# Two transformer layers: MoBA then MLA attention, each with gated convolutional FFN

A Trainium2 kernel in Tile, and a series of changes to it. Each change is traced through the code, then its result is given.

The kernel streams its weights from HBM in units of several pieces; `Stream` loads each unit into one of three `raw` slots and splits every piece into a high and a low F32R part in one of three `whi`/`wlo` pairs. The work is a list of quanta, one weight piece each, and every quantum multiplies its piece on TensorE into PSUM as high-high, high-low and low-high products. Norms, rotations, softmax steps, transposes and FFN elementwise work are planned beside the quanta, mostly with `at(q, ...)`, and run on ScalarE, VectorE, GpSimd and, for transposes and small products, TensorE. Under `tc.manual_schedule()` the loop over the quanta emits, for each quantum, the split, the matmuls and then that quantum's side list (quanta selected by `late` split last), and this order of emission decides which write a read sees. The framework derives the semaphores from the tile accesses, and tiles of one tag take turns in a fixed number of slots.

## The inputs

The reference program's inputs, by name, type and shape:

~~~text
x: float32 [1, 256, 2048]
attn_norm: float32 [2, 2048]
ffn_norm: float32 [2, 2048]
moba_wq: float32 [1, 2048, 2048]
moba_wk: float32 [1, 2048, 2048]
moba_wv: float32 [1, 2048, 2048]
moba_gq: float32 [1, 128]
moba_gk: float32 [1, 128]
moba_wo: float32 [1, 2048, 2048]
mla_wq_a: float32 [1, 2048, 512]
mla_g_qa: float32 [1, 512]
mla_wq_b: float32 [1, 512, 3072]
mla_wkv_a: float32 [1, 2048, 576]
mla_g_kva: float32 [1, 512]
mla_wkv_b: float32 [1, 512, 4096]
mla_g_qn: float32 [1, 128]
mla_g_kn: float32 [1, 128]
mla_g_qr: float32 [1, 64]
mla_g_kr: float32 [1, 64]
mla_wo: float32 [1, 2048, 2048]
swa_wq: float32 [0, 2048, 2048]
swa_wk: float32 [0, 2048, 256]
swa_wv: float32 [0, 2048, 256]
swa_gq: float32 [0, 64]
swa_gk: float32 [0, 64]
swa_sinks: float32 [0, 32]
swa_wo: float32 [0, 2048, 2048]
diff_wq: float32 [0, 2048, 2048]
diff_wk: float32 [0, 2048, 2048]
diff_wv: float32 [0, 2048, 2048]
diff_gq: float32 [0, 128]
diff_gk: float32 [0, 128]
diff_lq1: float32 [0, 128]
diff_lk1: float32 [0, 128]
diff_lq2: float32 [0, 128]
diff_lk2: float32 [0, 128]
diff_g_sub: float32 [0, 256]
diff_wo: float32 [0, 2048, 2048]
ffn_w_gate: float32 [2, 2048, 5632]
ffn_w_up: float32 [2, 2048, 5632]
ffn_conv_w: float32 [2, 3, 5632]
ffn_conv_b: float32 [2, 5632]
ffn_w_down: float32 [2, 5632, 2048]
~~~

## The kernel

This version passes the check below. Parts that the changes do not touch are left out, as marked.

~~~python
import math
from contextlib import ExitStack
import numpy as np
import concourse.bass as bass
import concourse.tile as tile
from concourse import mybir
from concourse._compat import with_exitstack
F32 = mybir.dt.float32
F32R = mybir.dt.float32r
BF16 = mybir.dt.bfloat16
AF = mybir.ActivationFunctionType
ALU = mybir.AluOpType
PSUM = bass.MemoryType.PSUM
P = 128
S = 256
D = 2048
NT = S // P
KD = D // P
H = 16
DFF = 5632
NF = DFF // P
EPS = 1e-6
NEG = -1e30
MOBA_SCALE = 128 ** -0.5
MLA_SCALE = 192 ** -0.5
KVN = 288
C_AN, C_FN, C_GQA, C_GKVA, C_GQN, C_GKN, C_CW = 0, 32, 64, 68, 72, 73, 74
C_CB = C_CW + 6 * NF
C_END = C_CB + 2 * NF
T_MC, T_MS, T_LC, T_LS = 0, 64, 128, 256
T_END = 384
G_Q, G_K, G_QR, G_KR = 0, 128, 256, 320
G_END = 384
AHEAD_UNITS = 3
PAIRS = 3
AHEAD_PIECES = 4
BY_PIECE = 5
WO_OPEN = 8
def halves(o):
    return o.rearrange("p (t s) -> p t s", t=2)
def woven(o):
    return o.rearrange("p t s -> p s t")
def unwoven(o):
    return o.rearrange("p (s t) -> p t s", t=2)
MLA_WEIGHTS = {"k": "mla_wkn", "q": "mla_wqn", "v": "mla_wv", "r": "mla_wqr"}
MLA_ORDER = [
# ... lines 47 to 49 left out
class Stream:
    def __init__(self, nc, raw_pool, part_pool, units, by_two):
        self.by_two = by_two
        self.nc, self.raw_pool, self.part_pool = nc, raw_pool, part_pool
        self.units = units
        self.pieces = [(u, i, n) for u, (_, k, n) in enumerate(units) for i in range(k)]
        self.raw, self.parts = {}, {}
        self.loaded = self.split_to = 0
    def load(self, upto):
        while self.loaded < min(upto, len(self.units)):
            u = self.loaded
            src, k, n = self.units[u]
            t = self.raw_pool.tile([P, 4 * 512], F32, name="raw")
            step = n if u < BY_PIECE else k * n
            for c in range(0, k * n, step):
                self.nc.sync.dma_start(t[:, c : c + step], src[:, c : c + step])
            self.raw[u] = t
            self.loaded += 1
    def begin(self, load_x):
        ends = (2, 2, 3, 4, 6, 6, 8, 8, 10, 10, 13, 16)
        load_x(0, 1)
        at = 1
        for u in range(AHEAD_UNITS):
            src, k, n = self.units[u]
            self.raw[u] = t = self.raw_pool.tile([P, 4 * 512], F32, name="raw")
            for i in range(k):
                queue = self.nc.scalar if u == i == 0 else self.nc.sync
                queue.dma_start(t[:, i * n : (i + 1) * n], src[:, i * n : (i + 1) * n])
                end = ends[u * k + i]
                if end > at:
                    load_x(at, end)
                    at = end
        self.loaded = AHEAD_UNITS
    def split(self, upto):
        while self.split_to < min(upto, len(self.pieces)):
            i = self.split_to
            u, j, n = self.pieces[i]
            self.load(u + AHEAD_UNITS)
            k = 2 if i % 2 == 0 and self.by_two(i) else 1
            if i % 2 == 0:
                self.pair = [
                    self.part_pool.tile([P, 2 * 512], F32R, name=name) for name in ("whi", "wlo")
                ]
            w = self.raw[u][:, j * n : (j + k) * n]
            hi, lo = (t[:, i % 2 * 512 : (i % 2 + k) * 512] for t in self.pair)
            if n < 512:
                w = w.rearrange("p (c s) -> p c s", s=n // 2)
                hi, lo = (t.rearrange("p (c s) -> p c s", s=256)[:, :, : n // 2] for t in (hi, lo))
            if i == 0:
                self.nc.vector.tensor_copy(hi, w)
            else:
                self.nc.scalar.copy(hi, w)
            self.nc.vector.tensor_tensor(lo, w, hi.bitcast(F32), op=ALU.subtract)
            for m in range(k):
                c = (i + m) % 2 * 512
                self.parts[i + m] = (*(t[:, c : c + 512] for t in self.pair), n)
            self.split_to += k
    def take(self, i):
        return self.parts.pop(i)
@with_exitstack
def trunk(ctx: ExitStack, tc: tile.TileContext, a, out):
    nc = tc.nc
    const = ctx.enter_context(tc.tile_pool(name="const", bufs=1))
    keep = ctx.enter_context(tc.tile_pool(name="keep", bufs=1))
    raw_pool = ctx.enter_context(tc.tile_pool(name="raw", bufs=AHEAD_UNITS))
    part_pool = ctx.enter_context(tc.tile_pool(name="parts", bufs=PAIRS))
    small = ctx.enter_context(tc.tile_pool(name="small", bufs=4))
    ps_acc = ctx.enter_context(tc.tile_pool(name="ps_acc", bufs=4, space=PSUM))
    ps_tp = ctx.enter_context(tc.tile_pool(name="ps_tp", bufs=2, space=PSUM))
    ps_sc = ctx.enter_context(tc.tile_pool(name="ps_sc", bufs=2, space=PSUM))
    ctx.enter_context(tc.manual_schedule())
    mm = nc.tensor.matmul
    def units_of(name, n=512):
        w = a[name]
        return [(w[u], w.shape[2] // n, n) for u in range(w.shape[0])]
    def grouped(name, per, g):
        return units_of(name)[g * per : (g + 1) * per]
    units = []
    for g in range(4):
# ... lines 129 to 137 left out
    units += units_of("mla_wo")
    units += units_of("ffn_gu1")
    units += units_of("ffn_down1")
    assert len(units) == 370
    def by_two(i):
        return 24 <= i < 4 * 48 or 4 * 196 <= i < 4 * 222
    def late(i):
        return 4 * 196 + 32 <= i < 4 * 222
    ws = Stream(nc, raw_pool, part_pool, units, by_two)
    att = ExitStack()
    att_pool = att.enter_context(tc.tile_pool(name="att", bufs=2))
    xT = keep.tile([P, KD, S], F32, name="xT")
    par = const.tile([P, C_END], F32, name="par")
    ones = const.tile([P, 1], F32, name="ones")
    nc.gpsimd.memset(ones, 1.0)
    zeros = const.tile([P, 512], BF16, name="zeros")
    nc.vector.memset(zeros, 0.0)
    idle = ps_sc.tile([P, 512], F32, name="sc")
    for _ in range(10):
        mm(idle, zeros[:, :P], zeros, start=True, stop=True)
    warm = const.tile([P, 1], F32, name="warm")
    nc.scalar.activation(warm, ones, AF.Square)
    nc.sync.dma_start(par[:, :C_CW], a["par"][:, :C_CW])
    ws.begin(lambda j0, j1: nc.sync.dma_start(xT[:, j0:j1, :], a["xT"][:, j0:j1, :]))
    tab = const.tile([P, T_END], F32, name="tab")
    gains = const.tile([P, G_END], F32, name="gains")
    head_gain = const.tile([P, 2], F32, name="head_gain")
    turned_tab = att_pool.tile([P, 2, 2 * NT, 32], F32, name="turned_tab", bufs=1)
    def load_gain(name, off):
        src = a[name]
        n = src.shape[1]
        nc.sync.dma_start(
            gains[:, off : off + n],
            bass.AP(tensor=src.tensor, offset=src.offset, ap=[[0, P], [1, n]]),
        )
    def load_moba():
        nc.sync.dma_start(tab[:, :T_LC], a["tab"][:, :T_LC])
        for i, (name, off) in enumerate((("moba_gq", G_Q), ("moba_gk", G_K))):
            load_gain(name, off)
            src = a[name]
            nc.sync.dma_start(
                head_gain[:, i : i + 1],
                bass.AP(tensor=src.tensor, offset=src.offset, ap=[[1, P], [1, 1]]),
            )
    def load_rest():
        nc.sync.dma_start(par[:, C_CW:], a["par"][:, C_CW:])
        nc.sync.dma_start(tab[:, T_LC:], a["tab"][:, T_LC:])
        load_gain("mla_g_qr", G_QR)
        load_gain("mla_g_kr", G_KR)
    def gained(dst, c, sn, rot, off):
        g = gains[:, off : off + rot]
        hf = rot // 2
        def over(s):
            return s[:, None, :].to_broadcast([P, NT, s.shape[1]])
        tc_ = tab[:, c : c + NT * rot].rearrange("p (t r) -> p t r", t=NT)
        ts_ = tab[:, sn : sn + NT * rot].rearrange("p (t r) -> p t r", t=NT)
        nc.vector.tensor_tensor(dst[:, :NT], tc_, over(g), op=ALU.mult)
        nc.vector.tensor_tensor(dst[:, NT:, :hf], ts_[:, :, :hf], over(g[:, hf:]), op=ALU.mult)
        nc.vector.tensor_tensor(dst[:, NT:, hf:], ts_[:, :, hf:], over(g[:, :hf]), op=ALU.mult)
    def moba_gains():
        nc.gpsimd.memset(head_gain[:32, :], 1.0)
        for i, off in enumerate((G_Q, G_K)):
            gained(turned_tab[:, i], T_MC, T_MS, 32, off)
    ident = const.tile([P, P], F32, name="ident")
    nc.gpsimd.memset(ident, 0.0)
# ... lines 203 to 206 left out
    mhalf = const.tile([P, 16], F32, name="mhalf")
    nc.gpsimd.memset(mhalf, -0.5)
    mask = const.tile([P, 3 * P], F32, name="mask")
    nc.gpsimd.memset(mask, 0.0)
    for c in (0, 2):
        nc.gpsimd.affine_select(
            out=mask[:, c * P : (c + 1) * P], in_=mask[:, c * P : (c + 1) * P],
            compare_op=ALU.is_ge, fill=NEG, base=0, pattern=[[-1, P]], channel_multiplier=1,
        )
    def table_for(f):
        nc.scalar.activation(warm, ones, f)
    quanta = []
    side, ahead = {}, {}
    def at(q, f, *args):
        side.setdefault(q, []).append((f, args))
    def first(q, f, *args):
        ahead.setdefault(q, []).append((f, args))
    def add(f, *args):
        quanta.append((f, args))
        return len(quanta) - 1
    def tok_major(state, lhs, kt, k_last, t_hi, t_lo, n):
        if kt == 0:
            state["acc"] = [ps_acc.tile([P, 512], F32, name="acc") for _ in range(NT)]
        src = lhs()
        def product(t, part):
            w = halves(t_lo if part == 1 else t_hi)[:, :, : n // 2]
            mm(
                state["acc"][t][:, :n], src[:, kt, t, int(part == 2)], woven(w),
                start=kt == 0 and part == 0, stop=kt == k_last and part == 2,
            )
        if state.get("first") and kt == 0:
            order = [(t, part) for part in range(3) for t in range(NT)]
        else:
            order = [(t, part) for t in range(NT) for part in range(3)]
        for t, part in order:
            product(t, part)
    def open_bank(state):
        state["acc"] = ps_acc.tile([P, 512], F32, name="acc")
# ... lines 245 to 272 left out
    class Norm:
        def __init__(self, gain_col, spread):
            self.gain_col, self.spread = gain_col, spread
            self.h, self.sq, self.kept = None, {}, None
        def high(self, j):
            if self.h is None:
                t = keep.tile([P, KD * 2 * S], F32R, name="h")
                self.h = t.rearrange("p (k t a s) -> p k t a s", k=KD, t=NT, a=2)
            g = par[:, self.gain_col + j : self.gain_col + j + 1]
            nc.scalar.activation(self.h[:, j, :, 0], halves(xT[:, j, :]), AF.Copy, scale=g)
        def low(self, j):
            g = par[:, self.gain_col + j : self.gain_col + j + 1]
            hi, lo = self.h[:, j, :, 0], self.h[:, j, :, 1]
            nc.vector.scalar_tensor_tensor(
                lo, halves(xT[:, j, :]), g, hi.bitcast(F32), op0=ALU.mult, op1=ALU.subtract
            )
        def scaled(self, j):
            self.high(j)
            self.low(j)
        def square(self, j):
            if j == 0:
                self.acc = small.tile([P, S], F32, name="nacc", bufs=1)
                nc.scalar.activation(self.acc, xT[:, j, :], AF.Square)
            else:
                self.sq[j] = small.tile([P, S], F32, name="nsq", bufs=3)
                nc.scalar.activation(self.sq[j], xT[:, j, :], AF.Square)
        def total(self, j):
            if j:
                nc.vector.tensor_tensor(self.acc, self.acc, self.sq.pop(j), op=ALU.add)
        def squares4(self, i):
            t = att_pool.tile([P, 4, S], F32, name=f"sq4{min(i, 1)}", bufs=1)
            nc.scalar.activation(t, xT[:, 4 * i : 4 * i + 4, :], AF.Square)
            if i == 0:
                self.acc4 = t
            self.sq4 = t
        def total4(self, i):
# ... lines 309 to 311 left out
            self.acc = small.tile([P, S], F32, name="nacc", bufs=1)
# ... lines 313 to 316 left out
        def plan(self, q, j):
            at(q, self.high, j)
            at(q, self.square, j)
            at(q + 1, self.low, j)
            at(q + 1, self.total, j)
        def now(self, j):
            self.high(j)
            self.square(j)
            self.low(j)
            self.total(j)
        def sums(self):
            self.rstd = column_rstd(self.acc, 1.0 / D, self.kept)
        def rows(self):
            self.rstd_b = spread_rows(self.rstd) if self.spread else None
    def column_rstd(acc, inv_n, kept=None):
        st = ps_tp.tile([P, 512], F32, name="tp")
        for t in range(NT):
            mm(st[:, t : t + 1], acc[:, t * P : (t + 1) * P], ones, start=True, stop=True)
        ms = small.tile([P, NT], F32, name="ms")
        nc.vector.tensor_scalar(ms, st[:, :NT], inv_n, EPS, op0=ALU.mult, op1=ALU.add)
        r = small.tile([P, NT], F32, name="rstd")
        nc.gpsimd.tensor_tensor(r, ms, mhalf[:, :NT], op=ALU.pow)
        if kept is not None:
            for f, o in kept:
                nc.vector.tensor_scalar(o, ms, EPS / (f * f), None, op0=ALU.mult)
        return r
    def spread_rows(r):
        pb = ps_tp.tile([P, 512], F32, name="tp")
        for t in range(NT):
            nc.tensor.transpose(
                pb[:, t * P : (t + 1) * P], r[:, t : t + 1].to_broadcast([P, P]), ident
            )
        rb = small.tile([P, S], F32, name="rstd_b", bufs=1)
        nc.scalar.copy(rb, pb[:, :S])
        return rb
    def residual(state, j, half):
        x = halves(xT[:, j, :])
        for i in range(2) if half is None else (half,):
            acc = unwoven(state["acc"][:, i * S : (i + 1) * S])
            nc.vector.tensor_tensor(x, x, acc, op=ALU.add)
    def store(j):
        nc.sync.dma_start(out[:, j, :], xT[:, j, :])
    class Heads:
        def __init__(self, state, n_heads, dh, tabs, scale, gain, factor=1.0, eps=None):
            self.eps, self.bufs = eps, 3 if eps is None else 2
            self.state, self.n, self.dh = state, n_heads, dh
            self.tabs, self.scale, self.gain, self.factor = tabs, scale, gain, factor
        def evac(self):
            n, dh = self.n, self.dh
            if dh == P:
                self.x = att_pool.tile([P, NT, n, dh], F32, name="qk", bufs=self.bufs)
            else:
                x = env["room"][:, 28:32].rearrange("p k s -> p (k s)")
                self.x = x.rearrange("p (t n d) -> p t n d", t=NT, n=n)
            for t in range(NT):
                dst = halves(self.x[:, t].rearrange("p n d -> p (n d)"))
                src = unwoven(self.state["acc"][t][:, : n * dh])
                if self.scale is None:
                    nc.scalar.copy(dst, src)
                else:
                    nc.scalar.activation(dst, src, AF.Copy, scale=self.scale()[:, t : t + 1])
        def squares(self):
            self.sq = att_pool.tile([P, NT * self.n, self.dh], F32, name="sq", tag="ro1", bufs=1)
            nc.scalar.activation(self.sq, self.x.rearrange("p t n d -> p (t n) d"), AF.Square)
        def squared(self):
            n = NT * self.n
            self.ms = small.tile([P, 16], F32, name="hms")[:, :n]
            nc.vector.tensor_reduce(
                out=self.ms, in_=self.sq, op=ALU.add, axis=mybir.AxisListType.X
            )
        def sums(self):
            n = NT * self.n
            f = self.factor
            if self.eps is None:
                nc.vector.tensor_scalar(
                    self.ms, self.ms, 1.0 / (self.dh * f * f), EPS / (f * f),
                    op0=ALU.mult, op1=ALU.add,
                )
# ... lines 395 to 401 left out
            self.r = small.tile([P, 16], F32, name="hr" if self.dh == P else "rr")[:, :n]
            nc.gpsimd.tensor_tensor(self.r, self.ms, mhalf[:, :n], op=ALU.pow)
        def inverse(self):
            n = NT * self.n
            self.inv = small.tile([P, 16], F32, name="hinv", bufs=2)[:, :n]
            nc.vector.reciprocal(self.inv, self.r)
        def over(self, other, i0):
            r = self.r.rearrange("p (t n) -> p t n", t=NT)
            o = other.inv.rearrange("p (t n) -> p t n", t=NT)[:, :, i0 : i0 + self.n]
            nc.vector.tensor_tensor(r, r, o, op=ALU.mult)
        def scaled(self):
            n = NT * self.n
            x = self.x.rearrange("p t n d -> p (t n) d")
            nc.vector.tensor_tensor(
                x, x, self.r[:, :, None].to_broadcast([P, n, self.dh]), op=ALU.mult
            )
        def rotate(self, stage):
# ... lines 419 to 423 left out
            def over(s):
                return s[:, :, None, :].to_broadcast([P, NT, n, s.shape[2]])
            ct, st = tab_[:, :NT], tab_[:, NT:]
            if stage == 0:
                self.rot_parts = [
                    att_pool.tile([P, NT, n, rot], F32, name=name, bufs=1) for name in ("ro1", "ro2")
# ... lines 430 to 441 left out
        def turned(self, pair, i0):
            tp = ps_tp.tile([P, 512], F32, name="tp")
# ... lines 444 to 450 left out
            pair["tp"] = tp
        def turned_out(self, dst, tp, i0):
            o = dst[:, i0 : i0 + 2, :].rearrange("p a s -> p (a s)")
            nc.scalar.activation(o, tp, AF.Copy, scale=self.gain())
    def three(o, w_hi, w_lo, m_hi, m_lo, start, stop):
        mm(o, w_hi, m_hi, start=start, stop=False)
        mm(o, w_hi, m_lo, start=False, stop=False)
        mm(o, w_lo, m_hi, start=False, stop=stop)
    class Head:
        def __init__(self, h, qT, kT, v, i, oT, scale, rope=None, parts=False):
            self.h, self.qT, self.kT, self.v, self.i = h, qT, kT, v, i
            self.oT, self.scale, self.rope, self.parts = oT, scale, rope, parts
        def factor(self):
            heads, i = self.scale
            return heads().r.rearrange("p (t n) -> p t n", t=NT)[:, :, i]
        def scores(self):
            sc = ps_sc.tile([P, 512], F32, name="sc")
# ... lines 468 to 479 left out
        def biased(self):
            self.s = att_pool.tile([P, 3 * P], F32, name="s", bufs=3)
            self.st = small.tile([P, 8], F32, name="sst")
# ... lines 483 to 490 left out
            )
        def exps(self):
            for c, n, k in ((0, P, 0), (P, S, 1)):
                nc.scalar.activation(
                    self.s[:, c : c + n], self.s[:, c : c + n], AF.Exp,
                    bias=self.st[:, 2 + k : 3 + k], scale=self.factor()[:, k : k + 1],
                    accum_out=self.st[:, 4 + k : 5 + k],
                )
        def normal(self):
            nc.vector.reciprocal(self.st[:, 6:8], self.st[:, 4:6])
            for c, n, k in ((0, P, 0), (P, S, 1)):
                nc.vector.tensor_scalar(
                    self.s[:, c : c + n], self.s[:, c : c + n], self.st[:, 6 + k : 7 + k], None,
                    op0=ALU.mult,
                )
        def turn(self):
            tp = ps_tp.tile([P, 512], F32, name="tp")
            for c in range(3):
                nc.tensor.transpose(tp[:, c * P : (c + 1) * P], self.s[:, c * P : (c + 1) * P], ident)
            self.tp = tp
        def turned(self):
            if not self.parts:
                self.pT = att_pool.tile([P, 3 * P], F32, name="pT", bufs=2)
                nc.scalar.copy(self.pT, self.tp[:, : 3 * P])
                return
            self.pT = att_pool.tile([P, 2, S], F32R, name="pT", bufs=2)
            self.pT1 = att_pool.tile([P, P], F32, name="pT1", bufs=2)
# ... lines 518 to 521 left out
        def values(self):
            o = ps_sc.tile([P, 512], F32, name="sc")
# ... lines 524 to 532 left out
            self.o = o
        def parted(self):
            oT = self.oT()
            hi, lo = oT[:, self.h, :, 0], oT[:, self.h, :, 1]
            o = halves(self.o[:, :S])
            nc.scalar.copy(hi, o)
            nc.vector.tensor_tensor(lo, o, hi.bitcast(F32), op=ALU.subtract)
        def plan(self, q, q_values):
            at(q, self.scores)
            at(q + 1, self.biased)
            at(q + 2, self.exps)
            at(q + 3, self.normal)
            at(q + 6, self.turn)
            at(q + 7, self.turned)
            at(q_values, self.values)
            at(q_values + 1, self.parted)
    n1 = Norm(C_AN, False)
    env = {}
    def moba_tiles(g):
        if g == 0:
            env["oT"] = att_pool.tile([P, H, NT, 2, P], F32R, name="oT", bufs=1)
        env["qT", g] = (
            att_pool.tile([P, 4, P], F32, name="q0", bufs=1),
            att_pool.tile([P, 2, 4, P], F32R, name="q1", bufs=1),
        )
        env["kT", g] = (
            att_pool.tile([P, 4, P], F32, name="k0", bufs=1),
            att_pool.tile([P, 2, 4, S], F32R, name="k", bufs=1),
        )
        env["v", g] = (
            att_pool.tile([P, 2, 512], F32R, name="v"), att_pool.tile([P, 512], F32, name="v1"),
        )
    def whole(o, src, gain):
        if gain is None:
            nc.scalar.copy(o, src)
        else:
            nc.scalar.activation(o, src, AF.Copy, scale=gain)
    def low_part(hi, lo, src, gain):
        if gain is None:
            nc.vector.tensor_tensor(lo, src, hi.bitcast(F32), op=ALU.subtract)
        else:
            nc.vector.scalar_tensor_tensor(
                lo, src, gain, hi.bitcast(F32), op0=ALU.mult, op1=ALU.subtract
            )
    def in_parts(hi, lo, src, gain):
        whole(hi, src, gain)
        low_part(hi, lo, src, gain)
    def queries_out(dst, tp, i0, gain):
        q0, q1 = dst
        src = tp.rearrange("p (a t s) -> p a t s", a=2, t=NT)
        hi, lo = q1[:, 0, i0 : i0 + 2], q1[:, 1, i0 : i0 + 2]
        whole(hi, src[:, :, 1], gain)
        whole(q0[:, i0 : i0 + 2], src[:, :, 0], gain)
        low_part(hi, lo, src[:, :, 1], gain)
    def keys_out(dst, tp, i0, gain):
        k0, k = dst
        src = tp.rearrange("p (a s) -> p a s", a=2)
        hi, lo = k[:, 0, i0 : i0 + 2], k[:, 1, i0 : i0 + 2]
        whole(hi, src, gain)
        whole(k0[:, i0 : i0 + 2], src[:, :, :P], gain)
        low_part(hi, lo, src, gain)
    def evac_parts(state, key, scale):
        v0, v1 = env[key]
# ... lines 596 to 603 left out
    def evac_values(state, key, scale):
        for t in range(NT):
            dst, src = halves(env[key][:, t, :]), unwoven(state["acc"][t][:, :512])
            if scale is None:
                nc.scalar.copy(dst, src)
            else:
                nc.scalar.activation(dst, src, AF.Copy, scale=scale()[:, t : t + 1])
    def plan_turns(q, hs, out):
        for i0 in (0, 2):
            pair = {}
            at(q + i0 // 2, hs.turned, pair, i0)
            at(q + i0 // 2 + 1, lambda p=pair, i0=i0: out(p["tp"], i0))
    at(-1, n1.scaled, 0)
    eps_qk = const.tile([P, 2, NT], F32, name="eps_qk")
    n1.kept = [(MOBA_SCALE, eps_qk[:, 0]), (1.0, eps_qk[:, 1])]
    at(12, load_moba)
    at(44, load_rest)
    at(20, moba_gains)
    for g in range(4):
        for kind in "qkv":
            state = {"first": g == 0 and kind == "q"}
            for kt in range(KD):
                q = add(tok_major, state, lambda: n1.h, kt, KD - 1)
                if g == 0 and kind == "q" and kt + 1 < KD:
                    first(q + 1, n1.scaled, kt + 1)
            if g == 0 and kind == "q":
                for i in range(4):
                    at(q + 5 + 3 * i, n1.squares4, i)
                for i in range(1, 5):
                    at(q + 7 + 3 * i, n1.total4, i)
                at(q + 25, n1.sums)
            if kind == "q":
                at(q, moba_tiles, g)
            if kind == "v":
                at(q, evac_parts, state, ("v", g), lambda: n1.rstd)
                q_v = q
                continue
            w = "qk".index(kind)
            hs = Heads(
                state, 4, P, lambda w=w: turned_tab[:, w], None,
                lambda w=w: head_gain[:, w : w + 1], 1.0 if w else MOBA_SCALE, eps_qk[:, w],
            )
            env[kind, g] = hs
            at(q, hs.evac)
            at(q + 1, hs.squares)
            if w:
                d = 0 if g else 9
                at(q + 2, hs.squared)
                at(q + d + 2, hs.sums)
                at(q + d + 5, hs.scaled)
                at(q + d + 5, hs.rotate, 0)
                at(q + d + 6, hs.rotate, 1)
                plan_turns(q + d + 9, hs, lambda tp, i0, g=g, hs=hs: keys_out(env["kT", g], tp, i0, hs.gain()))
                q_k = q + d + 11
            else:
                at(q + 2, hs.squared)
                at(q + (27 if g == 0 else 3), hs.sums)
                d = 0 if g else 2
                at(q + d + 4, hs.rotate, 0)
                at(q + d + 5, hs.rotate, 1)
                plan_turns(q + d + 8, hs, lambda tp, i0, g=g, hs=hs: queries_out(env["qT", g], tp, i0, hs.gain()))
        for i in range(4):
            hd = Head(
                4 * g + i, lambda g=g: env["qT", g], lambda g=g: env["kT", g], lambda g=g: env["v", g],
                i, lambda: env["oT"], (lambda g=g: env["q", g], i), parts=True,
            )
            q0 = q_k + 1 + (2 * i if g == 3 else 3 * i)
            hd.plan(q0, max(q0 + 9, q_v + 2 + i))
    def plan_wo(norm, order):
# ... lines 673 to 675 left out
        ready = []
        last = None
        for j, kq in order:
            wide = j >= WO_OPEN
            pr = j if wide else j // 2 - KD
            states.setdefault(pr, {})
            fresh = pr not in seen
            seen.add(pr)
            def work(t_hi, t_lo, n, j=j, kq=kq, pr=pr, fresh=fresh):
                if fresh:
                    open_bank(states[pr])
                feat_major(states[pr], lambda: env["oT"], 4 * kq, KD - 1, fresh, t_hi, t_lo, n, j % 2)
            def work_wide(t_hi, t_lo, n, kq=kq, pr=pr, fresh=fresh):
                feat_wide(states[pr], lambda: env["oT"], 4 * kq, KD - 1, fresh, t_hi, t_lo, n)
            last = add(work_wide if wide else work)
            done[j] = done.get(j, 0) + 1
            if wide:
                if done[j] == 4:
                    at(last, residual, states[pr], j, None)
                    ready.append((last, j))
            elif done[j] == 4 and done.get(j ^ 1, 0) == 4:
                for jj in (j & ~1, j | 1):
                    at(last, residual, states[pr], jj, jj % 2)
                    ready.append((last, jj))
        nxt = 0.0
        for i, (q, jj) in enumerate(ready):
            nxt = max(nxt, q + 1)
            if i < KD - 1:
                norm.plan(int(nxt), jj)
                nxt += 2.5
            else:
                at(int(nxt) - 1, norm.now, jj)
        at(last - 16, table_for, AF.Silu)
        at(last + 3, norm.sums)
        at(last + 4, norm.rows)
        return last
    n2 = Norm(C_FN, True)
    plan_wo(n2, WO_ORDER)
    ffn = {}
    def open_ffn(layer):
# ... lines 716 to 720 left out
        ffn["pool"] = ffn["stack"].enter_context(tc.tile_pool(name=f"ffn{layer}", bufs=2))
        ffn["a"] = ffn["pool"].tile([P, NF, NT, 2, P], F32R, name="a", bufs=1)
        ffn["g"] = [ffn["pool"].tile([P, S + 2], F32, name=f"g{i}", bufs=1) for i in range(2)]
        for g in ffn["g"]:
            nc.vector.memset(g[:, 0:2], 0.0)
    class FTile:
        def __init__(self, layer, j, norm):
            self.layer, self.j, self.norm = layer, j, norm
            self.gate, self.up = {}, {}
        def cw(self, i):
            c = C_CW + (self.layer * 3 + i) * NF + self.j
            return par[:, c : c + 1]
        def rest(self, state):
            state["lo"] = ffn["pool"].tile([P, S], F32, name="lo")
            nc.scalar.copy(state["lo"], state["acc"][:, S:])
        def total(self, state):
            nc.vector.tensor_tensor(state["lo"], state["lo"], state["acc"][:, :S], op=ALU.add)
            return unwoven(state["lo"])
        def evac_gate(self):
            self.g = ffn["g"][self.j % 2]
            nc.vector.tensor_tensor(
                halves(self.g[:, 2:]), self.total(self.gate), halves(self.norm.rstd_b), op=ALU.mult
            )
        def conv_last(self):
            self.c = ffn["pool"].tile([P, S], F32, name="c")
            cb = C_CB + self.layer * NF + self.j
            nc.scalar.activation(
                self.c, self.g[:, 2:], AF.Identity, bias=par[:, cb : cb + 1], scale=self.cw(2)
            )
        def conv_rest(self):
            for i in (1, 0):
                nc.vector.scalar_tensor_tensor(
                    self.c, self.g[:, i : i + S], self.cw(i), self.c, op0=ALU.mult, op1=ALU.add
                )
        def silu(self):
            nc.scalar.activation(self.c, self.c, AF.Silu)
        def scaled(self):
            nc.vector.tensor_tensor(self.c, self.c, self.norm.rstd_b, op=ALU.mult)
        def product(self):
            c = halves(self.c)
            nc.vector.tensor_tensor(c, c, self.total(self.up), op=ALU.mult)
        def high(self):
            nc.scalar.copy(ffn["a"][:, self.j, :, 0], halves(self.c))
        def low(self):
            hi, lo = ffn["a"][:, self.j, :, 0], ffn["a"][:, self.j, :, 1]
            nc.vector.tensor_tensor(lo, halves(self.c), hi.bitcast(F32), op=ALU.subtract)
# ... lines 767 to 807 left out
    def open_mla():
        nonlocal att_pool
        ffn["stack"].close()
        att_pool = att2.enter_context(tc.tile_pool(name="att2", bufs=2))
        env["ckv"] = att_pool.tile([P, NT, 2 * KVN], F32, name="ckv", tag="ro2", bufs=1)
        env["ckvT"] = att_pool.tile([P, 4, NT, 2, P], F32R, name="ckvT", bufs=1)
        env["cqT"] = att_pool.tile([P, 4, NT, 2, P], F32R, name="cqT", bufs=1)
        env["oT"] = att_pool.tile([P, H, NT, 2, P], F32R, name="oT", bufs=1)
        env["qr0"] = att_pool.tile([P, 8, P], F32, name="qr0", bufs=1)
        env["qr1"] = att_pool.tile([P, 2, 8, P], F32R, name="qr1", bufs=1)
        env["kr0"] = att_pool.tile([P, 2, P], F32, name="kr0", bufs=1)
        env["kr"] = att_pool.tile([P, 2, 2, S], F32R, name="kr", bufs=1)
    def kva_evac(state, half):
        for t in range(NT):
            nc.scalar.activation(
                halves(env["ckv"][:, t, half * KVN : (half + 1) * KVN]),
                unwoven(state["acc"][t][:, :KVN]),
                AF.Copy, scale=n3.rstd[:, t : t + 1],
            )
    def kva_stats():
        ss = small.tile([P, NT, 2], F32, name="kvss")
        for t in range(NT):
            for k, (lo, hi) in enumerate(((0, 512), (512, 576))):
                junk = att_pool.tile([P, 512], F32, name="kvjunk", tag="ro1", bufs=1)
# ... lines 832 to 836 left out
        ms = small.tile([P, NT * 2], F32, name="kvms")
        nc.vector.tensor_scalar(ms, ss.rearrange("p t k -> p (t k)"), EPS, None, op0=ALU.add)
        env["kvr"] = small.tile([P, NT * 2], F32, name="kvr")
        nc.gpsimd.tensor_tensor(env["kvr"], ms, mhalf[:, : NT * 2], op=ALU.pow)
    def kva_scale():
        r = env["kvr"]
        for t in range(NT):
            c = env["ckv"][:, t]
            nc.vector.tensor_scalar(c[:, :512], c[:, :512], r[:, 2 * t : 2 * t + 1], None, op0=ALU.mult)
            nc.vector.scalar_tensor_tensor(
                c[:, 512:], c[:, 512:], r[:, 2 * t + 1 : 2 * t + 2], gains[:, G_KR : G_KR + 64],
                op0=ALU.mult, op1=ALU.mult,
            )
    def kva_rotate():
        env["krr"] = att_pool.tile([P, NT, 2, 64], F32, name="krr", bufs=1)
        for t in range(NT):
# ... lines 853 to 855 left out
            t1 = att_pool.tile([P, 64], F32, name="kro1", bufs=2)
            t2 = att_pool.tile([P, 64], F32, name="kro2", bufs=2)
# ... lines 858 to 862 left out
    def kva_turn(r):
        tp = ps_tp.tile([P, 512], F32, name="tp")
        for t in range(NT):
            nc.tensor.transpose(
                tp[:, t * P : (t + 1) * P], env["ckv"][:, t, r * P : (r + 1) * P], ident
            )
        env["ckv_tp", r] = tp
    def kva_turned(r):
        hi, lo = env["ckvT"][:, r, :, 0], env["ckvT"][:, r, :, 1]
        g = par[:, C_GKVA + r : C_GKVA + r + 1]
        in_parts(hi, lo, halves(env["ckv_tp", r][:, :S]), g)
    def kr_turn():
        tp = env["kr_tp"] = ps_tp.tile([P, 512], F32, name="tp")
        for t in range(NT):
            nc.tensor.transpose(
                tp[:, t * P : (t + 1) * P], env["krr"][:, t].rearrange("p i d -> p (i d)"), ident
            )
    def kr_turned():
        tp = env["kr_tp"]
        for i in range(2):
            rows = slice(i * 64, (i + 1) * 64)
            hi, lo = env["kr"][:, i, 0], env["kr"][:, i, 1]
            nc.vector.tensor_copy(hi[rows], tp[rows, :S])
            nc.vector.tensor_tensor(lo[rows], tp[rows, :S], hi[rows].bitcast(F32), op=ALU.subtract)
            nc.vector.tensor_copy(env["kr0"][rows, i], tp[rows, :P])
    cq = {}
    def cq_part(state, r):
# ... lines 890 to 894 left out
        if r == 0:
            cq["acc"] = att_pool.tile([P, S], F32, name="cacc", bufs=1)
            nc.scalar.activation(halves(cq["acc"]), src, AF.Square)
        else:
            sq = small.tile([P, S], F32, name="nsq", bufs=3)
            nc.scalar.activation(halves(sq), src, AF.Square)
            nc.vector.tensor_tensor(cq["acc"], cq["acc"], sq, op=ALU.add)
    def cq_sums():
        st = ps_tp.tile([P, 512], F32, name="tp")
        for t in range(NT):
            mm(st[:, t : t + 1], cq["acc"][:, t * P : (t + 1) * P], ones, start=True, stop=True)
        ms = small.tile([P, NT], F32, name="cms")
# ... lines 907 to 911 left out
        f = small.tile([P, NT], F32, name="cf")
        nc.gpsimd.tensor_tensor(f, ms, mhalf[:, :NT], op=ALU.pow)
        cq["scale"] = small.tile([P, NT], F32, name="cscale", bufs=1)
        nc.vector.tensor_tensor(cq["scale"], f, r, op=ALU.mult)
    def gained_tables():
        env["gtab"] = att_pool.tile([P, 2 * NT, 64], F32, name="gtab", bufs=1)
        gained(env["gtab"], T_LC, T_LS, 64, G_QR)
        for i in range(2):
            rest = slice((1 - i) * 64, (2 - i) * 64)
            nc.gpsimd.memset(env["kr0"][:, i], 0.0)
            for t in range(2):
                nc.vector.tensor_copy(env["kr"][rest, i, t], zeros[rest, :S])
    for part in range(2):
        state = {}
        for kt in range(KD):
            q = add(tok_major, state, lambda: n3.h, kt, KD - 1)
            if part == kt == 0:
                at(q, open_mla)
            if part == 0 and kt == 8:
                at(q, gained_tables)
            if part == 0 and kt == 12:
                at(q, table_for, AF.Exp)
        at(q, kva_evac, state, part)
    at(q + 1, kva_stats)
    at(q + 4, kva_scale)
    at(q + 5, kva_rotate)
    for r in range(4):
        at(q + 7 + 2 * r, kva_turn, r)
# ... lines 940 to 942 left out
    for r in range(4):
        state = {}
        for kq in range(4):
            q = add(lambda t_hi, t_lo, n, st=state, kq=kq: feat_major(
                st, lambda: n3.h, 4 * kq, KD - 1, kq == 0, t_hi, t_lo, n))
        at(q, cq_part, state, r)
    at(q + 4, cq_sums)
    def open_room():
        t = keep.tile([P, KD * 2 * S], F32, name="room", tag="h")
        env["room"] = t[:, : 32 * S].rearrange("p (k s) -> p k s", k=32)
    at(q, open_room)
    def mla_tiles(g):
        i = 4 * (g % 2)
        env["qT", g] = env["room"][:, i : 4 + i]
        env["kT", g] = env["room"][:, 8 + i : 12 + i]
        i = 4 * (g % 3)
        env["v", g] = env["room"][:, 16 + i : 20 + i].rearrange("p (t c) s -> p t (c s)", t=NT)
    def column(c):
        return lambda: par[:, c : c + 1]
    for kind, g in MLA_ORDER:
# ... lines 963 to 991 left out
        at(q + 5, hs.scaled)
        plan_turns(q + 8, hs, lambda tp, i0, g=g, hs=hs, kind=kind: hs.turned_out(env[kind + "T", g], tp, i0))
        if kind == "q":
            for i in range(4):
                h = 4 * g + i
                hd = Head(
                    h, lambda g=g: env["qT", g], lambda g=g: env["kT", g], lambda g=g: env["v", g],
                    i, lambda: env["oT"], (lambda g=g: env["r", g // 2], h % 8),
                    rope=lambda h=h: (
                        env["qr0"][:, h // 2], env["qr1"][:, :, h // 2],
                        env["kr0"][:, h % 2], env["kr"][:, h % 2],
# ... lines 1003 to 1009 left out
    plan_down_feat(None)
    assert len(quanta) == len(ws.pieces), (len(quanta), len(ws.pieces))
    ws.split(1)
    for f, args in side.pop(-1):
        f(*args)
    for q, (f, args) in enumerate(quanta):
        for g, gargs in ahead.pop(q, []):
            g(*gargs)
        upto = q + min(1 + q // 6, AHEAD_PIECES) + (1 + q) % 2 * by_two(q)
        if not late(q):
            ws.split(upto)
        f(*args, *ws.take(q))
        for g, gargs in side.pop(q, []):
            g(*gargs)
        if late(q):
            ws.split(upto)
    for q in sorted(side):
        for g, gargs in side[q]:
            g(*gargs)
    ffn["stack"].close()
def wo_order(opened):
    order = []
    for lo, hi in ((0, opened), *((j, j + 2) for j in range(opened, KD, 2))):
        if hi - lo > 2:
            for kqs in ((0, 1), (2,), (3,)):
                order += [(j, kq) for j in range(lo, hi) for kq in kqs]
        else:
            order += [(j, kq) for j in range(lo, hi) for kq in range(4)]
    return order
WO_ORDER = WO_ORDER2 = wo_order(WO_OPEN)
def _units(pieces, per=4):
    n = pieces.shape[0]
    return np.ascontiguousarray(
        pieces.reshape(n // per, per, P, -1).transpose(0, 2, 1, 3).reshape(n // per, P, -1)
    )
def _by_token(w, n=512):
    k, m = w.shape
    return _units(w.reshape(k // P, P, m // n, n).transpose(2, 0, 1, 3).reshape(-1, P, n))
def _feature_pieces(w):
    k, m = w.shape
    return w.reshape(k // 512, 4, P, m // P, P).transpose(3, 0, 2, 1, 4).reshape(m // P, k // 512, P, 512)
def _by_feature(w, order=None):
    p = _feature_pieces(w)
    if order is not None:
        p = np.stack([p[j, kq] for j, kq in order])
    return _units(p.reshape(-1, P, 512))
def _columns(v):
    return v.reshape(-1, P).T
def _rotary(rot):
    half = rot // 2
    inv = np.float32(500000.0) ** (-np.arange(half, dtype=np.float32) / np.float32(half))
    ang = np.arange(S, dtype=np.float32)[:, None] * inv.astype(np.float32)[None, :]
    c, s = np.cos(ang).astype(np.float32), np.sin(ang).astype(np.float32)
    cc = np.concatenate([c, c], 1).reshape(NT, P, rot).transpose(1, 0, 2).reshape(P, NT * rot)
    ss = np.concatenate([-s, s], 1).reshape(NT, P, rot).transpose(1, 0, 2).reshape(P, NT * rot)
    return cc, ss
# ... lines 1066 to 1096 left out
def kernel(**inputs):
# ... lines 1098 to 1101 left out
    for name, v in _layout(inputs).items():
        v = np.ascontiguousarray(v)
        arrays[f"in_{name}"] = v
        aps[name] = nc.dram_tensor(
            f"in_{name}", v.shape, mybir.dt.from_np(v.dtype), kind="ExternalInput"
        ).ap()
    out = nc.dram_tensor("out_0", (P, KD, S), F32, kind="ExternalOutput").ap()
# ... lines 1109 to 1113 left out
~~~

## The check

Each version is built for the chip and then run in the instruction-level simulator with its race detector on. The run must end, and the outputs must be finite and agree with the reference within bounds. A version can fail by a data race (a PSUM bank conflict among them), a semaphore race, a deadlock, NaN or inf, wrong values, a read of memory that it has not written, or a refusal by the build. The simulator fills memory that was never written with NaN and refuses most reads of bytes that still belong to an earlier tile. Tile gives a tile its slot at its first write; tiles of one tag take their slots in the order in which the code first writes them, while other ready work may be reordered; a deadlock over slots is found when the kernel is built.

## Change 1, to the kernel above

This one passes the check and is taken as given; some later changes start from it.

~~~diff
--- before.py
+++ after.py
@@ -705,7 +705,6 @@
                 nxt += 2.5
             else:
                 at(int(nxt) - 1, norm.now, jj)
-        at(last - 16, table_for, AF.Silu)
         at(last + 3, norm.sums)
         at(last + 4, norm.rows)
         return last
@@ -929,8 +928,6 @@
                 at(q, open_mla)
             if part == 0 and kt == 8:
                 at(q, gained_tables)
-            if part == 0 and kt == 12:
-                at(q, table_for, AF.Exp)
         at(q, kva_evac, state, part)
     at(q + 1, kva_stats)
     at(q + 4, kva_scale)
~~~

## Change 2, on top of change 1

~~~diff
--- before.py
+++ after.py
@@ -141,8 +141,6 @@
     assert len(units) == 370
     def by_two(i):
         return 24 <= i < 4 * 48 or 4 * 196 <= i < 4 * 222
-    def late(i):
-        return 4 * 196 + 32 <= i < 4 * 222
     ws = Stream(nc, raw_pool, part_pool, units, by_two)
     att = ExitStack()
     att_pool = att.enter_context(tc.tile_pool(name="att", bufs=2))
@@ -162,7 +160,7 @@
     tab = const.tile([P, T_END], F32, name="tab")
     gains = const.tile([P, G_END], F32, name="gains")
     head_gain = const.tile([P, 2], F32, name="head_gain")
-    turned_tab = att_pool.tile([P, 2, 2 * NT, 32], F32, name="turned_tab", bufs=1)
+    turned_tab = const.tile([P, 2, 2 * NT, 32], F32, name="turned_tab")
     def load_gain(name, off):
         src = a[name]
         n = src.shape[1]
@@ -213,8 +211,6 @@
             out=mask[:, c * P : (c + 1) * P], in_=mask[:, c * P : (c + 1) * P],
             compare_op=ALU.is_ge, fill=NEG, base=0, pattern=[[-1, P]], channel_multiplier=1,
         )
-    def table_for(f):
-        nc.scalar.activation(warm, ones, f)
     quanta = []
     side, ahead = {}, {}
     def at(q, f, *args):
@@ -358,13 +354,13 @@
         nc.sync.dma_start(out[:, j, :], xT[:, j, :])
     class Heads:
         def __init__(self, state, n_heads, dh, tabs, scale, gain, factor=1.0, eps=None):
-            self.eps, self.bufs = eps, 3 if eps is None else 2
+            self.eps = eps
             self.state, self.n, self.dh = state, n_heads, dh
             self.tabs, self.scale, self.gain, self.factor = tabs, scale, gain, factor
         def evac(self):
             n, dh = self.n, self.dh
             if dh == P:
-                self.x = att_pool.tile([P, NT, n, dh], F32, name="qk", bufs=self.bufs)
+                self.x = att_pool.tile([P, NT, n, dh], F32, name="qk", bufs=2)
             else:
                 x = env["room"][:, 28:32].rearrange("p k s -> p (k s)")
                 self.x = x.rearrange("p (t n d) -> p t n d", t=NT, n=n)
@@ -647,7 +643,7 @@
             at(q, hs.evac)
             at(q + 1, hs.squares)
             if w:
-                d = 0 if g else 9
+                d = 0 if g else 6
                 at(q + 2, hs.squared)
                 at(q + d + 2, hs.sums)
                 at(q + d + 5, hs.scaled)
@@ -1012,14 +1008,10 @@
     for q, (f, args) in enumerate(quanta):
         for g, gargs in ahead.pop(q, []):
             g(*gargs)
-        upto = q + min(1 + q // 6, AHEAD_PIECES) + (1 + q) % 2 * by_two(q)
-        if not late(q):
-            ws.split(upto)
+        ws.split(q + min(1 + q // 6, AHEAD_PIECES) + (1 + q) % 2 * by_two(q))
         f(*args, *ws.take(q))
         for g, gargs in side.pop(q, []):
             g(*gargs)
-        if late(q):
-            ws.split(upto)
     for q in sorted(side):
         for g, gargs in side[q]:
             g(*gargs)
~~~

The change drops `late`, so every split precedes its quantum, moves `turned_tab` to `const`, gives every `qk` tile two buffers, removes `table_for`, and plans group 0's key steps from `hs.sums` on three quanta earlier. Two things are to be checked: whether `n1.sums` writes `eps_qk` before the key `hs.sums` reads it, and whether two `qk` slots cover all `Heads` tiles alive at once.

Group 0's queries are quanta 0 to 15, so `at(q + 25, n1.sums)` is planned with q = 15 and falls on quantum 40. Its keys are quanta 16 to 31, so q is 31 and, with `d = 0 if g else 6`, `at(q + d + 2, hs.sums)` falls on quantum 39. In the version it starts from, a d of 9 put that step on 42.

In the printed code `eps_qk` is written only through `n1.kept`: `column_rstd`, called by `n1.sums`, runs `nc.vector.tensor_scalar(o, ms, EPS / (f * f), None, op0=ALU.mult)` for each half. The loop over the quanta emits side list 39 before side list 40, and a read is ordered only behind writes emitted before it. The key `hs.sums` holds `eps_qk[:, 1]` as `self.eps` and, in the branch left out above, reads it while no instruction has written the tile. The query `hs.sums`, on 15 + 27 = 42, comes after the write.

The `qk` count does not move this: these heads have an `eps`, so `self.bufs` was already 2. The key statistics read bytes that were never written.

Verdict: it reads memory that it has not written, or goes out of bounds.

Result: the version read memory that it had not written, or went out of bounds.

~~~text
RuntimeError: Attempt to read data for sbuf tensor eps_qk_147 (id: 21) accessed memory that's uninitialized
~~~

## Change 3, on top of change 1

This one passes the check and is taken as given; a later change starts from it.

~~~diff
--- before.py
+++ after.py
@@ -141,8 +141,6 @@
     assert len(units) == 370
     def by_two(i):
         return 24 <= i < 4 * 48 or 4 * 196 <= i < 4 * 222
-    def late(i):
-        return 4 * 196 + 32 <= i < 4 * 222
     ws = Stream(nc, raw_pool, part_pool, units, by_two)
     att = ExitStack()
     att_pool = att.enter_context(tc.tile_pool(name="att", bufs=2))
@@ -162,7 +160,7 @@
     tab = const.tile([P, T_END], F32, name="tab")
     gains = const.tile([P, G_END], F32, name="gains")
     head_gain = const.tile([P, 2], F32, name="head_gain")
-    turned_tab = att_pool.tile([P, 2, 2 * NT, 32], F32, name="turned_tab", bufs=1)
+    turned_tab = const.tile([P, 2, 2 * NT, 32], F32, name="turned_tab")
     def load_gain(name, off):
         src = a[name]
         n = src.shape[1]
@@ -213,8 +211,6 @@
             out=mask[:, c * P : (c + 1) * P], in_=mask[:, c * P : (c + 1) * P],
             compare_op=ALU.is_ge, fill=NEG, base=0, pattern=[[-1, P]], channel_multiplier=1,
         )
-    def table_for(f):
-        nc.scalar.activation(warm, ones, f)
     quanta = []
     side, ahead = {}, {}
     def at(q, f, *args):
@@ -358,13 +354,13 @@
         nc.sync.dma_start(out[:, j, :], xT[:, j, :])
     class Heads:
         def __init__(self, state, n_heads, dh, tabs, scale, gain, factor=1.0, eps=None):
-            self.eps, self.bufs = eps, 3 if eps is None else 2
+            self.eps = eps
             self.state, self.n, self.dh = state, n_heads, dh
             self.tabs, self.scale, self.gain, self.factor = tabs, scale, gain, factor
         def evac(self):
             n, dh = self.n, self.dh
             if dh == P:
-                self.x = att_pool.tile([P, NT, n, dh], F32, name="qk", bufs=self.bufs)
+                self.x = att_pool.tile([P, NT, n, dh], F32, name="qk", bufs=2)
             else:
                 x = env["room"][:, 28:32].rearrange("p k s -> p (k s)")
                 self.x = x.rearrange("p (t n d) -> p t n d", t=NT, n=n)
@@ -1012,14 +1008,10 @@
     for q, (f, args) in enumerate(quanta):
         for g, gargs in ahead.pop(q, []):
             g(*gargs)
-        upto = q + min(1 + q // 6, AHEAD_PIECES) + (1 + q) % 2 * by_two(q)
-        if not late(q):
-            ws.split(upto)
+        ws.split(q + min(1 + q // 6, AHEAD_PIECES) + (1 + q) % 2 * by_two(q))
         f(*args, *ws.take(q))
         for g, gargs in side.pop(q, []):
             g(*gargs)
-        if late(q):
-            ws.split(upto)
     for q in sorted(side):
         for g, gargs in side[q]:
             g(*gargs)
~~~

## Change 4, to the kernel above

~~~diff
--- before.py
+++ after.py
@@ -1015,14 +1015,10 @@
     for q, (f, args) in enumerate(quanta):
         for g, gargs in ahead.pop(q, []):
             g(*gargs)
-        upto = q + min(1 + q // 6, AHEAD_PIECES) + (1 + q) % 2 * by_two(q)
-        if not late(q):
-            ws.split(upto)
+        ws.split(q + min(1 + q // 6, AHEAD_PIECES) + (1 + q) % 2 * by_two(q))
         f(*args, *ws.take(q))
         for g, gargs in side.pop(q, []):
             g(*gargs)
-        if late(q):
-            ws.split(upto)
     for q in sorted(side):
         for g, gargs in side[q]:
             g(*gargs)
~~~

The change calls `ws.split` before the matmuls of every quantum, where quanta selected by `late` previously called it after their side work. Two things are to be checked: whether the three `whi` and `wlo` pairs hold all pieces split but not yet multiplied in that range, and whether each earlier reader of a reused `raw` slot is issued before the load that refills it.

`late` selects quanta 816 to 887, all inside `by_two`. There `min(1 + q // 6, AHEAD_PIECES)` is 4, so an even q asks for q + 5 and splits pieces q + 4 and q + 5 as one pair. At an odd q `split_to` already stands at or beyond the bound, so nothing is emitted. Pieces q to q + 5 are three pairs, and `PAIRS = 3`. The new pair takes the slot of pieces q - 2 and q - 1, whose matmuls were emitted in the two quanta before this call. From piece 888 on, pieces split singly; at q = 886 the pairs alive are 886, 888 and 890, again three.

`raw` has three slots. The first split of unit u calls `self.load(u + AHEAD_UNITS)`, which loads unit u + 2 into the slot of unit u - 1. `split_to` only rises, so every copy and subtraction of unit u - 1 is emitted before that DMA.

Each wait of a moved split thus points at an instruction emitted earlier, and `ws.take(q)` finds its piece already split.

Verdict: it passes the check.

Result: the version passed the check.

## Change 5, on top of change 3

~~~diff
--- before.py
+++ after.py
@@ -60,9 +60,7 @@
             u = self.loaded
             src, k, n = self.units[u]
             t = self.raw_pool.tile([P, 4 * 512], F32, name="raw")
-            step = n if u < BY_PIECE else k * n
-            for c in range(0, k * n, step):
-                self.nc.sync.dma_start(t[:, c : c + step], src[:, c : c + step])
+            self.nc.sync.dma_start(t[:, : k * n], src)
             self.raw[u] = t
             self.loaded += 1
     def begin(self, load_x):
@@ -161,27 +159,24 @@
     gains = const.tile([P, G_END], F32, name="gains")
     head_gain = const.tile([P, 2], F32, name="head_gain")
     turned_tab = const.tile([P, 2, 2 * NT, 32], F32, name="turned_tab")
-    def load_gain(name, off):
-        src = a[name]
-        n = src.shape[1]
-        nc.sync.dma_start(
-            gains[:, off : off + n],
-            bass.AP(tensor=src.tensor, offset=src.offset, ap=[[0, P], [1, n]]),
-        )
-    def load_moba():
-        nc.sync.dma_start(tab[:, :T_LC], a["tab"][:, :T_LC])
-        for i, (name, off) in enumerate((("moba_gq", G_Q), ("moba_gk", G_K))):
-            load_gain(name, off)
+    def load_constants():
+        nc.sync.dma_start(par[:, C_CW:], a["par"][:, C_CW:])
+        nc.sync.dma_start(tab, a["tab"])
+        for off, name in (
+            (G_Q, "moba_gq"), (G_K, "moba_gk"), (G_QR, "mla_g_qr"), (G_KR, "mla_g_kr"),
+        ):
+            src = a[name]
+            n = src.shape[1]
+            nc.sync.dma_start(
+                gains[:, off : off + n],
+                bass.AP(tensor=src.tensor, offset=src.offset, ap=[[0, P], [1, n]]),
+            )
+        for i, name in enumerate(("moba_gq", "moba_gk")):
             src = a[name]
             nc.sync.dma_start(
                 head_gain[:, i : i + 1],
                 bass.AP(tensor=src.tensor, offset=src.offset, ap=[[1, P], [1, 1]]),
             )
-    def load_rest():
-        nc.sync.dma_start(par[:, C_CW:], a["par"][:, C_CW:])
-        nc.sync.dma_start(tab[:, T_LC:], a["tab"][:, T_LC:])
-        load_gain("mla_g_qr", G_QR)
-        load_gain("mla_g_kr", G_KR)
     def gained(dst, c, sn, rot, off):
         g = gains[:, off : off + rot]
         hf = rot // 2
@@ -612,9 +607,8 @@
     at(-1, n1.scaled, 0)
     eps_qk = const.tile([P, 2, NT], F32, name="eps_qk")
     n1.kept = [(MOBA_SCALE, eps_qk[:, 0]), (1.0, eps_qk[:, 1])]
-    at(12, load_moba)
-    at(44, load_rest)
-    at(20, moba_gains)
+    at(9, load_constants)
+    at(17, moba_gains)
     for g in range(4):
         for kind in "qkv":
             state = {"first": g == 0 and kind == "q"}
@@ -627,7 +621,7 @@
                     at(q + 5 + 3 * i, n1.squares4, i)
                 for i in range(1, 5):
                     at(q + 7 + 3 * i, n1.total4, i)
-                at(q + 25, n1.sums)
+                at(q + 21, n1.sums)
             if kind == "q":
                 at(q, moba_tiles, g)
             if kind == "v":
@@ -643,7 +637,7 @@
             at(q, hs.evac)
             at(q + 1, hs.squares)
             if w:
-                d = 0 if g else 9
+                d = 0 if g else 6
                 at(q + 2, hs.squared)
                 at(q + d + 2, hs.sums)
                 at(q + d + 5, hs.scaled)
@@ -653,11 +647,10 @@
                 q_k = q + d + 11
             else:
                 at(q + 2, hs.squared)
-                at(q + (27 if g == 0 else 3), hs.sums)
-                d = 0 if g else 2
-                at(q + d + 4, hs.rotate, 0)
-                at(q + d + 5, hs.rotate, 1)
-                plan_turns(q + d + 8, hs, lambda tp, i0, g=g, hs=hs: queries_out(env["qT", g], tp, i0, hs.gain()))
+                at(q + (23 if g == 0 else 3), hs.sums)
+                at(q + 4, hs.rotate, 0)
+                at(q + 5, hs.rotate, 1)
+                plan_turns(q + 8, hs, lambda tp, i0, g=g, hs=hs: queries_out(env["qT", g], tp, i0, hs.gain()))
         for i in range(4):
             hd = Head(
                 4 * g + i, lambda g=g: env["qT", g], lambda g=g: env["kT", g], lambda g=g: env["v", g],
~~~

The change makes `Stream.load` load each of its units with one DMA, merges the constant loads into `load_constants`, and plans `moba_gains`, `n1.sums` and several query and key steps earlier. Two things are to be checked: whether `n1.sums` follows the last `total4` and writes `eps_qk` before both `hs.sums` read it, and whether `moba_gains` fills `turned_tab` from loaded `tab` and `gains` before the first `hs.rotate`.

After group 0's query loop q is 15, so `n1.total4` falls on quanta 25, 28, 31 and 34 and `at(q + 21, n1.sums)` on 36. There `column_rstd` writes both halves of `eps_qk` through `kept`. The query `hs.sums` is on 15 + 23 = 38. The key loop ends at q = 31, so with d = 6 its `hs.sums` is on 39. Both reads are emitted after the writes, and the framework orders them so. The key turns end on 48, and group 0's first `scores` is on 49.

`load_constants` runs on 9 and `moba_gains` on 17; the first `hs.rotate` is the query's, on 15 + 4 = 19. `gained` reads `tab` and `gains` behind the DMAs of quantum 9 and fills `turned_tab` two quanta before that rotation. The memset of `head_gain[:32, :]` follows its DMA, and `queries_out` first uses the gain on 24. The merged loads cover the same columns: 128 plus 256 of `tab`, `par[:, C_CW:]` and four gains.

In `load`, `_units` packs four pieces per row, so `src` has exactly `k * n` columns.

Verdict: it passes the check.

Result: the version passed the check.
